# A change to a kernel

A Trainium2 kernel in Tile for eight cores. Each change is traced through the code before it is run; then its result is given, and at the end why.

## The inputs

From the reference program:

~~~python
D_MODEL = 1024
BATCH = 1
SEQ = 256
DEPTH = 2
GRID_W = 64
CTX_LEN = 256
NA_HEADS = 8
HEAD_DIM = 64
NA_WIDTH = NA_HEADS * HEAD_DIM
WIN_H_MAX = 8
WIN_W = 16
QBLK_W = 16
KBLK_W = QBLK_W + WIN_W
ROPE_THETA = 100.0
HY_WIDTH = 512
HY_ORDER = 2
HY_SHORT = 3
HY_BANDS = 16
HY_EMB = 1 + 2 * HY_BANDS
HY_FILTER_HIDDEN = 64
HY_SIN_FREQ = 1.0
HY_MAX_DECAY = math.log(1e-2) / 0.3
HY_MIN_DECAY = math.log(1e-2) / 1.5
N_BRANCH = 2
IN_COLS = 3 * NA_WIDTH + (HY_ORDER + 1) * HY_WIDTH + N_BRANCH * D_MODEL
N_GROUPS = 4
EXPERTS_PER_GROUP = 8
N_EXPERTS = N_GROUPS * EXPERTS_PER_GROUP
TOP_K = 2
D_EXPERT = 256
EPS = 1e-6
F32 = jnp.float32
kernel_name = 'hybrid_natten_hyena_hmoe_block'
_drawn_inputs = setup_float32
def setup_float32(seed: int = 0) -> dict:
    key = jax.random.key(0)
    ks = list(jax.random.split(key, 40))
    cnt = [0]
    def nrm(shape, scale):
        k = ks[cnt[0]]
        cnt[0] += 1
        return scale * jax.random.normal(k, shape, F32)
    D = D_MODEL
    G, E, F = N_GROUPS, EXPERTS_PER_GROUP, D_EXPERT
    return {
        'x': nrm((BATCH, SEQ, D), 1.0),
        'c': nrm((BATCH, D), 1.0),
        'ctx': nrm((BATCH, CTX_LEN, D), 1.0),
        'c_ctx': nrm((D,), 1.0),
        'ada_w': nrm((DEPTH, D, 6 * D), 0.5 * D ** -0.5),
        'ada_b': nrm((DEPTH, 6 * D), 0.02),
        'norm_mix': 1.0 + nrm((DEPTH, D), 0.05),
        'norm_ffn': 1.0 + nrm((DEPTH, D), 0.05),
        'w_in': nrm((DEPTH, D, IN_COLS), D ** -0.5),
        'q_norm': 1.0 + nrm((DEPTH, HEAD_DIM), 0.05),
        'k_norm': 1.0 + nrm((DEPTH, HEAD_DIM), 0.05),
        'rpb': nrm((DEPTH, NA_HEADS, 2 * WIN_H_MAX - 1, 2 * WIN_W - 1), 0.1),
        'short_w': nrm((DEPTH, HY_SHORT, (HY_ORDER + 1) * HY_WIDTH), 0.5),
        'short_b': nrm((DEPTH, (HY_ORDER + 1) * HY_WIDTH), 0.02),
        'flt_w1': nrm((DEPTH, HY_EMB, HY_FILTER_HIDDEN), HY_EMB ** -0.5),
        'flt_b1': nrm((DEPTH, HY_FILTER_HIDDEN), 0.1),
        'flt_w2': nrm((DEPTH, HY_FILTER_HIDDEN, HY_FILTER_HIDDEN), HY_FILTER_HIDDEN ** -0.5),
        'flt_b2': nrm((DEPTH, HY_FILTER_HIDDEN), 0.1),
        'flt_w3': nrm((DEPTH, HY_FILTER_HIDDEN, 2 * HY_ORDER * HY_WIDTH), HY_FILTER_HIDDEN ** -0.5),
        'hy_skip': nrm((DEPTH, HY_ORDER, HY_WIDTH), 1.0),
        'w_br_a': nrm((DEPTH, NA_WIDTH, D), NA_WIDTH ** -0.5),
        'w_br_b': nrm((DEPTH, HY_WIDTH, D), HY_WIDTH ** -0.5),
        'w_out': nrm((DEPTH, D, D), D ** -0.5),
        'w_group': nrm((DEPTH, D, G), D ** -0.5),
        'b_group': nrm((DEPTH, G), 0.01),
        'w_router': nrm((DEPTH, D, G * E), D ** -0.5),
        'b_router': nrm((DEPTH, G * E), 0.01),
        'moe_w1': nrm((DEPTH, G, E, D, F), D ** -0.5),
        'moe_w3': nrm((DEPTH, G, E, D, F), D ** -0.5),
        'moe_w2': nrm((DEPTH, G, E, F, D), F ** -0.5),
    }
def setup_float32(seed=0):
    import zlib
    import numpy as np
    out = dict(_drawn_inputs(seed))
    spreads = {}
    factors = {'q_norm': 8.0,
     'k_norm': 8.0,
     'rpb': 23.03,
     'short_b': 6.476,
     'flt_b1': 5.444,
     'flt_b2': 4.581,
     'b_group': 7.448,
     'b_router': 5.667}
    for name, (base, spread) in spreads.items():
        noise = np.random.default_rng([zlib.crc32(name.encode()), seed]).standard_normal(out[name].shape)
        drawn = base * np.exp(spread * noise) if base else spread * noise
        out[name] = jnp.asarray(drawn.astype(out[name].dtype))
    for name, factor in factors.items():
        out[name] = (out[name] * factor).astype(out[name].dtype)
    return out
def setup_inputs():
    return {k: jnp.asarray(v).astype(jnp.bfloat16) for k, v in setup_float32(0).items()}
~~~

## The kernel

This version passes the check below. Parts that the changes do not touch are left out, as marked.

~~~python
import math
import numpy as np
import ml_dtypes
import concourse.bass as bass
from concourse import mybir
from concourse.kernels.custom_comms.mesh import tile_mesh_allgather_device, tile_mesh_alltoall_device
BF = mybir.dt.bfloat16
HF = mybir.dt.float16
F32 = mybir.dt.float32
U32 = mybir.dt.uint32
ACT = mybir.ActivationFunctionType
ALU = mybir.AluOpType
AX = mybir.AxisListType
G = [list(range(8))]
EPS = 1e-6
CORES = ("core_a", "core_b", "hbm")
def input_shard_spec():
    return {
        "ada_w": (None, None, CORES),
        "ada_b": (None, CORES),
        "rpb": (None, CORES, None, None),
        "moe_w1": (None, None, CORES, None, None),
        "moe_w3": (None, None, CORES, None, None),
        "moe_w2": (None, None, CORES, None, None),
    }
def _consts():
# ... lines 27 to 31 left out
    C, S = np.cos(ang), np.sin(ang)
# ... lines 33 to 51 left out
    for h, ps in enumerate((rows, cols)):
# ... lines 53 to 62 left out
    m = np.tile(m[::-1], (2, 4))
    c["mask"] = np.broadcast_to(m[:, None], (128, 2, 256)).astype(bf)
    sel = np.zeros((32, 8, 4, 128))
    for r in range(8):
# ... lines 67 to 69 left out
    for h in range(2):
        fl[h * 64:h * 64 + 64, h * 64:h * 64 + 64] = np.eye(64)[::-1]
    c["flip"] = fl.astype(bf)
    c["sel"] = sel.astype(np.float16)
    c["identh"] = np.eye(128).astype(np.float16)
    c["identb"] = np.eye(128).astype(bf)
    io = np.broadcast_to(np.arange(32, dtype=np.float32), (128, 32))
    c["fpack"] = np.concatenate([np.eye(128), io], 1).astype(np.float32)
    c["bpack"] = np.concatenate([c["dftf"].reshape(128, -1), c["dfti"].reshape(128, -1), c["flip"], c["mask"].reshape(128, -1)], 1)
    for k in ("dftf", "dfti", "flip", "mask"):
        del c[k]
    return c
def kernel(tc, ins, outs):
    nc = tc.nc
    out = outs[0]
    V, A, PE, GP, SP = nc.vector, nc.scalar, nc.tensor, nc.gpsimd, nc.sync
    C = {k: nc.inline_tensor(v, name="c_" + k) for k, v in _consts().items()}
    pid = SP.partition_id()
    from contextlib import ExitStack
    es = ExitStack()
    const = es.enter_context(tc.sbuf_pool(name="const", bufs=1))
    wp = es.enter_context(tc.sbuf_pool(name="wp", bufs=1))
    big = es.enter_context(tc.sbuf_pool(name="big", bufs=1))
    wk = es.enter_context(tc.sbuf_pool(name="wk", bufs=1))
    psp = es.enter_context(tc.psum_pool(name="psp", bufs=8))
    def ps(shape, dt=F32):
        return psp.tile(shape, dt, name="ps", tag="ps")
    def ct(shape, dt, name):
        return const.tile(shape, dt, name=name)
    def load_const(name, shape, dt, eng):
        t = ct(shape, dt, "k_" + name)
        eng.dma_start(out=t[:], in_=C[name][:])
        return t
    def gate(dst, src):
        GP.tensor_copy(dst, src)
    W = {}
    ENG = mybir.EngineType
# ... lines 107 to 109 left out
    def load_ada(l, after=None):
        t = wp.tile([128, 8, 768], BF, name="ada%d" % l, tag="wo")
        if after is not None:
            gate(t[0:1, 0, 0:1], after)
        for q in range(2):
            SP.dma_start(out=t[:, q * 4:(q + 1) * 4, :], in_=ins["ada_w"][l, q * 512:(q + 1) * 512, :].rearrange("(k p) c -> p k c", p=128))
        W["ada", l] = t
    def win_piece(l, g):
        src = ins["w_in"][l].rearrange("(k p) c -> p k c", p=128)
        t = W["win", l]
        if g < 6:
            SP.dma_start(out=t[:, :, g * 64:(g + 1) * 64], in_=src[:, :, bass.ds(pid * 64 + g * 512, 64)])
        else:
            g -= 6
            SP.dma_start(out=t[:, :, 384 + g * 128:512 + g * 128], in_=src[:, :, bass.ds(pid * 128 + 3072 + g * 1024, 128)])
    def alloc_win(l):
        W["win", l] = wp.tile([128, 8, 640], BF, name="win%d" % l, tag="win")
    def rsqrt(x, shape, nm):
        y = wk.tile(shape, F32, name="rq" + nm, tag="rq" + nm)
        t = wk.tile(shape, F32, name="rt" + nm, tag="rt" + nm)
        I32 = mybir.dt.int32
        V.tensor_scalar(t[:].bitcast(I32), x.bitcast(I32), 1, None, ALU.logical_shift_right)
        V.tensor_scalar(y[:].bitcast(I32), t[:].bitcast(I32), -1.0, 1597463007.0, ALU.mult, ALU.add)
        for _ in range(2):
            V.tensor_tensor(t[:], y[:], y[:], ALU.mult)
            V.scalar_tensor_tensor(t[:], t[:], -0.5, x, ALU.mult, ALU.mult)
            V.scalar_tensor_tensor(y[:], t[:], 1.5, y[:], ALU.add, ALU.mult)
        return y
    rowsA = ct([32, 128], BF, "rowsA")
    rowsB = ct([64, 128], BF, "rowsB")
    V.memset(rowsB[:], 0.0)
    onesb = ct([128, 128], BF, "onesb")
    V.memset(onesb[:], 1.0)
    onesf = ct([128, 128], F32, "onesf")
    V.memset(onesf[:], 1.0)
    SP.dma_start(out=rowsA[0:8, :], in_=ins["c"][0].rearrange("(k p) -> k p", p=128))
    A.dma_start(out=rowsA[8:16, :], in_=ins["c_ctx"].rearrange("(k p) -> k p", p=128))
    identb = load_const("identb", [128, 128], BF, A)
    A.dma_start(out=rowsA[16:28, :], in_=ins["ada_b"].rearrange("l (j p) -> (l j) p", p=128))
    xt = []
    for s, nm in enumerate(("x", "ctx")):
        t = big.tile([128, 2, 1024], BF, name="xt%d" % s, tag=("yp0", "cwb")[s])
        SP.dma_start(out=t[:], in_=ins[nm][0].rearrange("(i p) d -> p i d", p=128))
        xt.append(t)
    load_ada(0)
    zT = load_const("zT", [33, 256], F32, GP)
    fw1 = ct([33, 2, 64], BF, "fw1b")
    GP.dma_start(out=fw1[:], in_=ins["flt_w1"].rearrange("l k c -> k l c"))
    GP.dma_start(out=rowsB[48:50, 0:64], in_=ins["flt_b1"][:, :])
    GP.dma_start(out=rowsB[50:52, 0:64], in_=ins["flt_b2"][:, :])
    GP.dma_start(out=rowsB[0:16, :], in_=ins["norm_mix"].rearrange("l (k p) -> (l k) p", p=128))
    GP.dma_start(out=rowsB[16:32, :], in_=ins["norm_ffn"].rearrange("l (k p) -> (l k) p", p=128))
    fw2 = ct([64, 2, 64], BF, "fw2b")
    GP.dma_start(out=fw2[:], in_=ins["flt_w2"].rearrange("l k c -> k l c"))
    identh = load_const("identh", [128, 128], HF, GP)
    swr = ins["short_w"].rearrange("l k c -> (l k) c")
    for row, c0, off in ((32, 0, 0), (32, 64, 512), (38, 64, 1024)):
        SP.dma_start(out=rowsB[row:row + 6, c0:c0 + 64], in_=swr[:, bass.ds(pid * 64 + off, 64)])
    for row, c0, off in ((44, 0, 0), (44, 64, 512), (46, 64, 1024)):
        SP.dma_start(out=rowsB[row:row + 2, c0:c0 + 64], in_=ins["short_b"][:, bass.ds(pid * 64 + off, 64)])
    alloc_win(0)
    for g in range(3):
        win_piece(0, g)
    fw3 = ct([64, 2, 4, 64], BF, "fw3b")
    for l in range(2):
        SP.dma_start(out=fw3[:, l], in_=ins["flt_w3"][l].rearrange("k (a c) -> k a c", a=4)[:, :, bass.ds(pid * 64, 64)])
    pA = ps([128, 32], BF)
    PE.transpose(pA[:, 0:28], rowsA[0:28, :], identb[0:28, 0:28])
    TA = ct([128, 28], F32, "TA")
    V.tensor_copy(TA[:], pA[:, 0:28])
    th = ct([128, 16], F32, "cth")
    A.activation(th[:], TA[:, 0:16], ACT.Tanh, scale=0.5)
    V.tensor_scalar(th[:], th[:], 1.0, 0.5, ALU.add, ALU.mult)
    csil = ct([128, 2, 8], BF, "csil")
    V.tensor_tensor(csil[:].rearrange("p s k -> p (s k)"), th[:], TA[:, 0:16], ALU.mult)
    MA, MOD = {}, {}
    def mod_gather(l):
        mc = ct([128, 6, 2], F32, "modc%d" % l)
        for h in range(2):
            p = ps([128, 6, 2])
            for j in range(6):
                for k in range(4):
                    PE.matmul(p[:, j], W["ada", l][:, h * 4 + k, j * 128:(j + 1) * 128], csil[:, :, h * 4 + k], start=(k == 0), stop=(k == 3))
            V.tensor_tensor(mc[:], p[:], mc[:] if h else TA[:, 16 + 6 * l:22 + 6 * l].unsqueeze(2).to_broadcast([128, 6, 2]), ALU.add)
        ma = ct([128, 8, 12], F32, "moda%d" % l)
        tile_mesh_allgather_device(tc, ma[:], mc[:].rearrange("p j s -> p (j s)"), "R p f -> S p R f", replica_groups=G)
        MA[l] = ma
    def mod_finish(l):
        m = MA[l][:].rearrange("p r (j s) -> p (r j) s", s=2)
        r = {}
        for w, (ish, isc, nm) in enumerate(((0, 1, "1"), (3, 4, "2"))):
            a = ct([128, 8, 2], F32, "A%s%d" % (nm, l))
            V.scalar_tensor_tensor(a[:], m[:, isc * 8:isc * 8 + 8, :], 1.0,
                                   TB[:, w * 16 + l * 8:w * 16 + l * 8 + 8].unsqueeze(2).to_broadcast([128, 8, 2]), ALU.add, ALU.mult)
            r["A" + nm] = a[:]
            r["B" + nm] = m[:, ish * 8:ish * 8 + 8, :]
            if l == 0 and w == 0:
                yield r
        g1 = ct([128, 8, 2], F32, "G1h%d" % l)
        V.tensor_scalar(g1[:], m[:, 16:24, :], 0.5, None, ALU.mult)
        r["G1"] = g1[:]
        r["G2"] = m[:, 40:48, :]
        MOD[l] = r
        yield r
    fw1f = ct([33, 2, 64], F32, "fw1f")
    V.tensor_copy(fw1f[:], fw1[:])
    fw2f = ct([64, 2, 64], F32, "fw2f")
    V.tensor_copy(fw2f[:], fw2[:])
    pB = ps([128, 64], BF)
    PE.transpose(pB[:, 0:52], rowsB[0:52, :], identb[0:52, 0:52])
    TB = ct([128, 52], F32, "TB")
    V.tensor_copy(TB[:], pB[:, 0:52])
    FH = ct([64, 2, 256], F32, "FH")
    def filter_hidden(j, dst, rhs):
        w = (fw1f, fw2f)[j]
        p = ps([64, 2, 256])
        for l in range(2):
            PE.matmul(p[:, l], w[:, l, :], rhs(l), start=True, stop=True)
        x = wk.tile([64, 2, 256], F32, name="fx", tag="u1")
        for l in range(2):
            V.tensor_scalar(x[:, l], p[:, l], TB[0:64, 48 + 2 * j + l:49 + 2 * j + l], None, ALU.add)
        km = big.tile([64, 2, 256], F32, name="fk", tag="nxa")
        MG = 12582912.0
        V.tensor_scalar(km[:], x[:], 1.0 / (2 * math.pi), MG, ALU.mult, ALU.add)
        V.tensor_scalar(km[:], km[:], MG, -2 * math.pi, ALU.subtract, ALU.mult)
        V.tensor_tensor(x[:], x[:], km[:], ALU.add)
        V.tensor_scalar(x[:], x[:], 3.1415925, -3.1415925, ALU.min, ALU.max)
        A.activation(dst[:], x[:], ACT.Sin)
    filter_hidden(0, FH, lambda l: zT[:])
    xh = big.tile([128, 8, 2, 256], HF, name="xh", tag="ev")
    def x_scale(s):
        ss0 = ct([128, 2], F32, "ss0%d" % s)
        for i in range(2):
            sq = wk.tile([128, 1024], BF, name="sq0", tag="sq0", bufs=2)
            A.activation(sq[:], xt[s][:, i, :], ACT.Square, accum_out=ss0[:, i:i + 1])
        V.tensor_scalar(ss0[:], ss0[:], 1.0 / 1024, EPS, ALU.mult, ALU.add)
        rs0 = rsqrt(ss0[:], [128, 2], "0")
        xns = []
        for i in range(2):
            xn = wk.tile([128, 1024], HF, name="xn0", tag="xn0", bufs=2)
            V.tensor_scalar(xn[:], xt[s][:, i, :], rs0[:, i:i + 1], None, ALU.mult)
            xns.append(xn)
        return xns
    def x_turn(s, xns):
        for i in range(2):
            pt = ps([128, 8, 128], HF)
            for k in range(8):
                PE.transpose(pt[:, k, :], xns[i][:, k * 128:(k + 1) * 128], identh[:])
            if i == 0:
                V.tensor_copy(xh[:, :, s, i * 128:(i + 1) * 128], pt[:])
            else:
                A.copy(xh[:, :, s, i * 128:(i + 1) * 128], pt[:])
    x_turn(0, x_scale(0))
    filter_hidden(1, FH, lambda l: FH[:, l, :])
    xn1 = x_scale(1)
    mod_gather(0)
    x_turn(1, xn1)
    fpack = load_const("fpack", [128, 160], F32, GP)
    identf, iota = fpack[:, 0:128], fpack[:, 128:160]
    rope = load_const("rope", [128, 2, 2, 2, 64], F32, GP)
    gnb = ct([128, 2, 2, 64], BF, "gnb")
    GP.dma_start(out=gnb[:, :, 0, :], in_=ins["q_norm"][:, :].partition_broadcast(128))
    GP.dma_start(out=gnb[:, :, 1, :], in_=ins["k_norm"][:, :].partition_broadcast(128))
    wr = ct([128, 2, 8, 36], BF, "wr")
    br = ct([64, 2, 36], BF, "br")
    gnf = ct([128, 2, 2, 64], F32, "gnf")
    mf0 = mod_finish(0)
    m0 = next(mf0)
    h0 = big.tile([128, 8, 2, 256], HF, name="h0", tag="h0")
    for s in range(2):
        for k in range(8):
            a, b = m0["A1"][:, k, s:s + 1], m0["B1"][:, k, s:s + 1]
            if k % 8 in (1, 4, 6):
                A.activation(h0[:, k, s, :], xh[:, k, s, :], ACT.Identity, scale=a, bias=b)
            else:
                V.tensor_scalar(h0[:, k, s, :], xh[:, k, s, :], a, b, ALU.mult, ALU.add)
    pro.close()
    next(mf0)
    V.tensor_scalar(gnf[:, :, 0, :], gnb[:, :, 0, :], 0.125, None, ALU.mult)
    V.tensor_copy(gnf[:, :, 1, :], gnb[:, :, 1, :])
    gate(W["win", 0][0:1, 0, 192:193], MA[0][0:1, 0, 0:1])
    for g in range(3, 6):
        win_piece(0, g)
    bpack = load_const("bpack", [128, 2688], BF, SP)
    dftf = bpack[:, 0:1024].rearrange("p (a i f) -> p a i f", a=2, i=2)
    dfti = bpack[:, 1024:2048].rearrange("p (a i f) -> p a i f", a=2, i=2)
    flip = bpack[:, 2048:2176]
    mask = bpack[:, 2176:2688].rearrange("p (i c) -> p i c", i=2)
    decay = ct([128, 2, 2, 64], F32, "decay")
    SP.dma_start(out=decay[:], in_=C["decay"][:, :, :, bass.ds(pid * 64, 64)])
    skip = ct([128, 2, 2, 64], BF, "skip")
    SP.dma_start(out=skip[:].rearrange("p l o c -> p (l o) c"),
                 in_=ins["hy_skip"].rearrange("l o c -> (l o) c")[:, bass.ds(pid * 64, 64)].partition_broadcast(128))
    for g in range(6, 8):
        win_piece(0, g)
    def load_bias(l):
        bias = ct([128, 2, 256], BF, "bias%d" % l)
        rp = ins["rpb"]
        for qr in range(4):
            i, h = qr // 2, qr % 2
            base = rp[l, 0, 0, 0:1]
            src = bass.AP(base.tensor, base.offset + (7 - qr) * 31 + 15 - 63, [[1, 64], [31, 4], [1, 64]])
            SP.dma_start(out=bias[h * 64:(h + 1) * 64, i, :].rearrange("p (r c) -> p r c", r=4), in_=src)
        V.tensor_tensor(bias[:], bias[:], mask, ALU.min)
        W["bias", l] = bias
    load_bias(0)
    xo = big.tile([64, 1024], BF, name="xo", tag="yr1")
    SP.dma_start(out=xo[0:32, :], in_=ins["x"][0, bass.ds(pid * 32, 32), :])
    SP.dma_start(out=xo[32:64, :], in_=ins["ctx"][0, bass.ds(pid * 32, 32), :])
    def load_wab(l):
        wab = wp.tile([128, 8, 1024], BF, name="wab%d" % l, tag="wab")
        SP.dma_start(out=wab[0:64], in_=ins["w_br_a"][l].rearrange("(r p) d -> p r d", p=64))
        SP.dma_start(out=wab[64:128], in_=ins["w_br_b"][l].rearrange("(r p) d -> p r d", p=64))
        W["wab", l] = wab
    def load_wo(l, after=None):
        wo = wp.tile([128, 8, 1024], BF, name="wo%d" % l, tag="wo")
        for q in range(2):
            if after is not None and q == 0:
                gate(wo[0:1, 0, 0:1], after)
            SP.dma_start(out=wo[:, q * 4:(q + 1) * 4, :], in_=ins["w_out"][l, q * 512:(q + 1) * 512, :].rearrange("(k p) d -> p k d", p=128))
        W["wo", l] = wo
    def load_w13(l, e, after=None):
        for nm in ("w1", "w3"):
            w = wp.tile([128, 8, 256], BF, name="%s_%d_%d" % (nm, l, e), tag=nm, bufs=4)
            if after is not None and nm == "w1":
                gate(w[0:1, 0, 0:1], after)
            SP.dma_start(out=w[:], in_=ins["moe_" + nm][l, e, 0].rearrange("(k p) f -> p k f", p=128))
            W[nm, l, e] = w
    def load_w2(l, e, after=None):
        w2 = wp.tile([128, 2, 1024], BF, name="w2_%d_%d" % (l, e), tag="w2", bufs=4)
        if after is not None:
            gate(w2[0:1, 0, 0:1], after)
        SP.dma_start(out=w2[:], in_=ins["moe_w2"][l, e, 0].rearrange("(k p) d -> p k d", p=128))
        W["w2", l, e] = w2
    load_wab(0)
    load_wo(0)
    for l in range(2):
        GP.dma_start(out=wr[:, l, :, 0:4], in_=ins["w_group"][l].rearrange("(k p) c -> p k c", p=128))
        GP.dma_start(out=wr[:, l, :, 4:36], in_=ins["w_router"][l].rearrange("(k p) c -> p k c", p=128))
    GP.dma_start(out=br[:, :, 0:4], in_=ins["b_group"][:, :].partition_broadcast(64))
    GP.dma_start(out=br[:, :, 4:36], in_=ins["b_router"][:, :].partition_broadcast(64))
    selt = ct([32, 4, 128], HF, "selt")
    SP.dma_start(out=selt[:], in_=C["sel"][:, bass.ds(pid, 1), :, :].rearrange("p o g c -> p (o g) c"))
    FK = {}
    def filter_rest(l):
        w3 = ct([64, 256], F32, "fw3%d" % l)
        V.tensor_copy(w3[:], fw3[:, l].rearrange("p a c -> p (a c)"))
        h2 = FH[:, l]
        p3 = ps([128, 2, 2, 128])
        for i in range(2):
            PE.matmul(p3[:, i], h2[:, i * 128:(i + 1) * 128], w3[:], start=True, stop=True)
        hh = wk.tile([128, 2, 2, 2, 64], F32, name="fhh", tag="u1")
        for o in range(2):
            V.tensor_tensor(hh[:, :, :, o, :], p3[:].rearrange("p l d (o c) -> p l d o c", o=2)[:, :, :, o, :], decay[:], ALU.mult)
        ab = big.tile([128, 2, 2, 128], F32, name="fab", tag="nxa")
        A.activation(ab[:].rearrange("p l d c -> p (l d c)"), hh[:].rearrange("p l d o c -> p (l d o c)"), ACT.Abs)
        pn = ps([128, 128])
        for i in range(4):
            PE.matmul(pn[:], onesf[:], ab[:, i // 2, i % 2], start=(i == 0), stop=(i == 3))
        inv = big.tile([128, 128], F32, name="finv", tag="finv")
        V.tensor_scalar(inv[:], pn[:], EPS, None, ALU.add)
        V.reciprocal(inv[:], inv[:])
        SD = big.tile([128, 2, 2, 128], BF, name="fsd", tag="nsq")
        h4 = hh[:].rearrange("p l d o c -> p l d (o c)")
        GP.tensor_tensor(SD[:, 0], h4[:, :, 0], h4[:, :, 1], ALU.add)
        V.tensor_tensor(SD[:, 1], h4[:, :, 0], h4[:, :, 1], ALU.subtract)
        K = ct([128, 2, 2, 2, 64], F32, "K%d" % l)
        Kv = K[:].rearrange("p a j o c -> p a j (o c)")
        pk = ps([128, 2, 2, 128])
        for a in range(2):
            for j in range(2):
                for i in range(2):
                    PE.matmul(pk[:, a, j], dftf[:, a, i, j * 128:(j + 1) * 128], SD[:, a, i], start=(i == 0), stop=(i == 1))
        V.tensor_tensor(K[:].rearrange("p a j o c -> p (a j) (o c)"), pk[:].rearrange("p a j c -> p (a j) c"),
                        inv[:].unsqueeze(1).to_broadcast([128, 4, 128]), ALU.mult)
        GP.tensor_tensor(Kv[:, 0], Kv[:, 0], skip[:, l].rearrange("p o c -> p (o c)").unsqueeze(1).to_broadcast([128, 2, 128]), ALU.add)
        FK[l] = K
    xres = big.tile([128, 8, 2, 32], F32, name="xres")
    ard = big.tile([128, 8, 2, 64], BF, name="ard")
    GP.memset(ard[:], 0.0)
    hev = None
    for l in range(2):
        last = l == 1
        ns = 1 if last else 2
        T = 32 * ns
        N = 8 * T
        win = W["win", l]
        if l == 0:
            def hl(k, s, i):
                return h0[:, k, s, i * 128:(i + 1) * 128]
            def hr(k):
                return h0[:, k, :, :]
        else:
            hc = big.tile([128, 8, 2, 8, 32], HF, name="hc", tag="h0")
            for k in range(8):
                (V.tensor_copy if k % 2 == 0 else A.copy)(hc[:, k], hev[:, :, k].rearrange("p r s t -> p s r t"))
            def hl(k, s, i):
                return hc[:, k, s, 4 * i:4 * i + 4, :].rearrange("p r t -> p (r t)")
            def hr(k):
                return hev[:, :, k, 0, :]
        ah = big.tile([128, 8, ns, 32], BF, name="ah%d" % l, tag="ah")
        gs = big.tile([128, 8, 2, ns, 32], BF, name="gs%d" % l, tag="gs")
        gr = big.tile([128, 8, 2, ns * 32], BF, name="gr%d" % l, tag="gr")
        HV = {}
        def hyena_proj():
            scf = TB[:, 32:48]
            pu = ps([128, ns, 256])
            for k in range(8):
                PE.matmul(pu[:].rearrange("p s t -> p (s t)"), win[:, k, 192:320], hr(k), start=(k == 0), stop=(k == 7))
            pu2 = ps([128, ns, 256])
            for k in range(8):
                PE.matmul(pu2[64:128].rearrange("p s t -> p (s t)"), win[:, k, 320:384], hr(k), start=(k == 0), stop=(k == 7))
            u1 = big.tile([128, ns, 256], F32, name="u1_%d" % l, tag="u1")
            u1b = big.tile([64, ns, 256], BF, name="u1b_%d" % l, tag="u1b")
            u2 = big.tile([128, ns, 256], F32, name="u2_%d" % l, tag="u2")
            for (dst, src, sl, lo) in ((u1, pu, 0, 0), (u2, pu2, 1, 64)):
                tap = lambda i: TB[lo:, 32 + sl * 6 + l * 3 + i:33 + sl * 6 + l * 3 + i]
                A.activation(dst[lo:], src[lo:], ACT.Identity, scale=tap(1), bias=TB[lo:, 44 + sl * 2 + l:45 + sl * 2 + l])
                V.scalar_tensor_tensor(dst[lo:, :, 1:256], src[lo:, :, 0:255], tap(0), dst[lo:, :, 1:256], ALU.mult, ALU.add)
                V.scalar_tensor_tensor(dst[lo:, :, 0:255], src[lo:, :, 1:256], tap(2), dst[lo:, :, 0:255], ALU.mult, ALU.add)
                if sl == 0:
                    A.copy(u1b[:], u1[0:64])
            HV["u"] = (u1, u1b, u2)
        def hyena():
            u1, u1b, u2 = HV["u"]
            K = FK[l]
            z, zlo = u1b, 0
            for o in range(2):
                pz = ps([128, 2, ns, 64], BF)
                for i in range(2):
                    for s in range(ns):
                        PE.transpose(pz[:, i, s, :], z[zlo:zlo + 64, s, i * 128:(i + 1) * 128], identb[zlo:zlo + 64, zlo:zlo + 64])
                zt = wk.tile([128, 2, ns, 64], BF, name="zt", tag="zt")
                A.copy(zt[:], pz[:])
                yield
                pf = ps([128, 2, 2, ns, 64])
                for j in range(2):
                    for a in range(2):
                        for i in range(2):
                            PE.matmul(pf[:, j, a].rearrange("p s c -> p (s c)"), dftf[:, a, i, j * 128:(j + 1) * 128],
                                      zt[:, i].rearrange("p s c -> p (s c)"), start=(i == 0), stop=(i == 1))
                yield
                prod = wk.tile([128, 2, 2, 2, ns, 64], BF, name="prod", tag="prod")
                for ka in range(2):
                    V.tensor_tensor(prod[:, ka].rearrange("p j a s c -> p j (a s) c"), pf[:].rearrange("p j a s c -> p j (a s) c"),
                                    K[:, ka, :, o, :].unsqueeze(2).to_broadcast([128, 2, 2 * ns, 64]), ALU.mult)
                    yield
                XW = wk.tile([128, 2, 2, ns, 64], BF, name="XW", tag="XW")
                V.tensor_tensor(XW[:, 0], prod[:, 0, :, 0], prod[:, 1, :, 1], ALU.subtract)
                V.tensor_tensor(XW[:, 1], prod[:, 1, :, 0], prod[:, 0, :, 1], ALU.add)
                yield
                pc = ps([128, ns, 256])
                for s in range(ns):
                    n = 0
                    for a in range(2):
                        for j in range(2):
                            PE.matmul(pc[64:128, s, :], XW[:, a, j, s, :], dfti[:, a, j, :], start=(n == 0), stop=(n == 3))
                            n += 1
                yield
                if o == 0:
                    z1 = wk.tile([128, ns, 256], BF, name="z1", tag="z1")
                    V.tensor_tensor(z1[64:128], pc[64:128], u1[64:128], ALU.mult)
                    z, zlo = z1, 64
                else:
                    for s in range(ns):
                        V.tensor_tensor(ah[64:128, :, s, :], pc[64:128, s, :].rearrange("p (a t) -> p a t", t=32),
                                        u2[64:128, s, :].rearrange("p (a t) -> p a t", t=32), ALU.mult)
                yield
        AT = {}
        def qkv():
            pq = ps([128, 2, 2, 128])
            pv = ps([128, 2, 2, 64])
            for s in range(2):
                for i in range(2):
                    for k in range(8):
                        PE.matmul(pq[:, s, i, :], hl(k, s, i), win[:, k, 0:128], start=(k == 0), stop=(k == 7))
                    for k in range(8):
                        PE.matmul(pv[:, s, i, :], hl(k, s, i), win[:, k, 128:192], start=(k == 0), stop=(k == 7))
            AT["p"] = (pq, pv)
        def attn_norm():
            pq, pv = AT["p"]
            pf = pq[:].rearrange("p s i (a d) -> p (s i a) d", a=2)
            sq = wk.tile([128, 8, 64], F32, name="sqk", tag="sq0", bufs=2)
            A.activation(sq[:], pf, ACT.Square)
            v = big.tile([128, 2, 2, 64], BF, name="v%d" % l, tag="v")
            A.copy(v[:], pv[:])
            ss = wk.tile([128, 8], F32, name="ssk", tag="ssk")
            V.tensor_reduce(ss[:], sq[:], AX.X, ALU.add)
            V.tensor_scalar(ss[:], ss[:], 1.0 / 64, EPS, ALU.mult, ALU.add)
            yield
            rs = rsqrt(ss[:], [128, 8], "k")
            yield
            qn = wk.tile([128, 8, 64], F32, name="qn", tag="xn0", bufs=2)
            V.tensor_tensor(qn[:], pf, rs[:].unsqueeze(2).to_broadcast([128, 8, 64]), ALU.mult)
            qnv = qn[:].rearrange("p (s i a) d -> p s i (a d)", s=2, i=2)
            gn = gnf[:, l].rearrange("p a d -> p (a d)").unsqueeze(1).to_broadcast([128, 2, 128])
            q0 = wk.tile([128, 2, 2, 64], F32, name="q0", tag="q0")
            V.tensor_tensor(q0[:].rearrange("p i a d -> p i (a d)"), qnv[:, 0], gn, ALU.mult)
            q1 = wk.tile([128, 2, 2, 64], HF, name="q1", tag="q1")
            GP.tensor_tensor(q1[:].rearrange("p i a d -> p i (a d)"), qnv[:, 1], gn, ALU.mult)
            yield
            r1 = wk.tile([128, 2, 2, 64], F32, name="r1", tag="r1")
            r2 = wk.tile([128, 2, 2, 64], F32, name="r2", tag="r2")
            rot = wk.tile([128, 2, 2, 64], HF, name="rot", tag="rot")
            pl = wk.tile([128, 2, 64], HF, name="qpl", tag="qpl")
            A.copy(pl[:], q0[:, :, 0, :])
            GP.tensor_tensor(r1[:], q0[:], rope[:, 0], ALU.mult)
            h5 = lambda t: t.rearrange("p i a (h b j) -> p (i a h) b j", h=2, b=2)
# ... lines 518 to 526 left out
            t1 = wk.tile([64, 4, 128], HF, name="qkT1", tag="qkT1")
# ... lines 528 to 534 left out
            t0 = wk.tile([64, 6, 128], HF, name="qkT0", tag="qkT0")
# ... lines 536 to 538 left out
        def attn_soft():
# ... lines 540 to 543 left out
            for s in range(ns):
                nk = 4 if s == 0 else 2
                Pm = wk.tile([128, 2, 128 * nk], HF, name="Pm%d" % s, tag=("sq0", "Pm1")[s], bufs=(2, 1)[s])
                for i in range(2):
                    S = ps([128, 128 * nk])
# ... lines 549 to 554 left out
                    mx = wk.tile([128, 1], F32, name="mx", tag="mx", bufs=4)
                    V.tensor_reduce(mx[:], S[:], AX.X, ALU.max, negate=True)
                    sm = wk.tile([128, 1], F32, name="sm", tag="sm", bufs=4)
# ... lines 558 to 560 left out
                    V.tensor_scalar(Pm[:, i, :], Pm[:, i, :], sm[:], None, ALU.mult)
                    yield
                pT = ps([128, nk, 2, 128], HF)
                for i in range(2):
                    for k in range(nk):
                        PE.transpose(pT[:, k, i, :], Pm[:, i, k * 128:(k + 1) * 128], identh[:])
                PT = wk.tile([128, nk, 2, 128], HF, name="PT%d" % s, tag=("xn0", "PT1")[s], bufs=(2, 1)[s])
                V.tensor_copy(PT[:, 0:nk // 2], pT[:, 0:nk // 2])
                A.copy(PT[:, nk // 2:], pT[:, nk // 2:])
                yield
                po = ps([64, 256])
                for k in range(nk):
                    vt = v[:, k // 2, k % 2, :] if s == 0 else v[:, 1, k, :]
                    PE.matmul(po[:], vt, PT[:, k].rearrange("p i t -> p (i t)"), start=(k == 0), stop=(k == nk - 1))
                A.copy(ah[0:64, :, s, :], po[:].rearrange("p (a t) -> p a t", t=32))
                yield
        def gates():
            for g in range(2):
                p = ps([128, ns, 8, 32])
                for k in range(8):
                    PE.matmul(p[:].rearrange("p s a t -> p (s a t)"), win[:, k, 384 + g * 128:512 + g * 128], hr(k), start=(k == 0), stop=(k == 7))
                A.activation(gs[:, :, g], p[:].rearrange("p s a t -> p a s t"), ACT.Tanh, scale=0.5)
            tile_mesh_alltoall_device(tc, gr[:].rearrange("p r g t -> p r (g t)"), gs[:].rearrange("p r g s t -> p r (g s t)"), replica_groups=G)
        def weave(*gens):
            gens = list(gens)
            while gens:
                for g in list(gens):
                    try:
                        next(g)
                    except StopIteration:
                        gens.remove(g)
        def chain(*gens):
            for g in gens:
                yield from g()
        if l == 0:
            qkv()
            hyena_proj()
            filter_rest(0)
            gates()
            weave(chain(attn_norm, attn_soft), hyena())
            pt = ps([128, 8, 64], BF)
            for k in range(8):
                PE.transpose(pt[:, k, :], xo[:, k * 128:(k + 1) * 128], identb[0:64, 0:64])
            V.tensor_copy(xres[:].rearrange("p k s t -> p k (s t)"), pt[:])
        else:
            hyena_proj()
            gates()
            qkv()
            weave(hyena(), chain(attn_norm, attn_soft))
        ar = big.tile([128, 8, T], BF, name="ar%d" % l, tag="ar")
        tile_mesh_alltoall_device(tc, ar[:], ah[:].rearrange("p r s t -> p r (s t)"), replica_groups=G)
        if l == 0:
            load_w13(0, 0, ar[0:1, 0, 0:1])
            load_w13(0, 1)
        V.tensor_copy(ard[0:64, :, 0, 0:T], ar[0:64])
        A.copy(ard[64:128, :, 1, 0:T], ar[64:128])
        wab, wo = W["wab", l], W["wo", l]
        y = big.tile([128, 8, T], BF, name="y%d" % l, tag="y")
        for hf in range(2):
# ... lines 620 to 623 left out
            for d2 in range(2):
                dd = slice(hf * 4 + d2 * 2, hf * 4 + d2 * 2 + 2)
                yab = wk.tile([128, 2, 2, T], BF, name="yab", tag="yab", bufs=2)
# ... lines 627 to 632 left out
        if l == 0:
            xr = xres
        else:
            xr = big.tile([128, 8, 1, 32], F32, name="xr1")
            GP.tensor_copy(xr[:], xres[:, :, 0:1, :])
        def bc(ap, k0=0, k1=8, st=ns):
            return ap[:, k0:k1, 0:st].rearrange("p k s -> p (k s)").unsqueeze(2).to_broadcast([128, (k1 - k0) * st, 32]) if st == 2 \
                else ap[:, k0:k1, 0:1].to_broadcast([128, k1 - k0, 32])
        def fl(ap):
            return ap.rearrange("p k s t -> p (k s) t")
        def resid(p, g, k0=0, k1=8):
            tmp = wk.tile([128, (k1 - k0) * ns, 32], F32, name="rtmp", tag="u1", bufs=1)
            V.tensor_tensor(tmp[:], p.rearrange("p k (s t) -> p (k s) t", t=32), bc(g, k0, k1), ALU.mult)
            V.tensor_tensor(fl(xr[:, k0:k1]), fl(xr[:, k0:k1]), tmp[:], ALU.add)
        def norm(a, b, dst, nst):
            sq = big.tile([128, 8, nst * 32], BF, name="nsq", tag="nsq")
            A.activation(sq[:], xr[:].rearrange("p k s t -> p k (s t)"), ACT.Square)
            pn = ps([128, nst * 32])
            for k in range(8):
                PE.matmul(pn[:], onesb[:], sq[:, k, :], start=(k == 0), stop=(k == 7))
            xa = big.tile([128, 8 * nst, 32], F32, name="nxa", tag="nxa")
            V.tensor_tensor(xa[:], fl(xr[:]), bc(a, 0, 8, nst), ALU.mult)
            ms = wk.tile([128, nst * 32], F32, name="nms", tag="nms")
            V.tensor_scalar(ms[:], pn[:], 1.0 / 1024, EPS, ALU.mult, ALU.add)
            rs = rsqrt(ms[:], [128, nst * 32], "n%d" % nst)
            V.tensor_tensor(xa[:].rearrange("p (k s) t -> p k (s t)", s=nst), xa[:].rearrange("p (k s) t -> p k (s t)", s=nst),
                            rs[:].unsqueeze(1).to_broadcast([128, 8, nst * 32]), ALU.mult)
            V.tensor_tensor(fl(dst[:]), xa[:], bc(b, 0, 8, nst), ALU.add)
        resid(po[:], MOD[l]["G1"])
        h2 = big.tile([128, 8, ns, 32], HF, name="h2_%d" % l, tag="h2")
        norm(MOD[l]["A2"], MOD[l]["B2"], h2, ns)
        ev = big.tile([128, 8, 8, T], HF, name="ev%d" % l, tag="ev")
# ... lines 665 to 667 left out
        for k in range(8):
            PE.matmul(pl_[:], h2[:, k].rearrange("p s t -> p (s t)"), wr[:, l, k, :], start=(k == 0), stop=(k == 7))
        def rt(shape, dt, nm):
            return wk.tile(shape, dt, name="r_" + nm, tag="r_" + nm, bufs=1)
        g8 = rt([T, 8], F32, "g8")
        GP.memset(g8[:], -1e30)
        lg = rt([T, 36], F32, "lg")
# ... lines 675 to 711 left out
        cwa = big.tile([32, 8, T], HF, name="cwa%d" % l, tag="cwa")
        tile_mesh_allgather_device(tc, cwa[:], cwT[:], "R p f -> S p R f", replica_groups=G)
        cwb = big.tile([128, 4, N], BF, name="cwb%d" % l, tag="cwb")
# ... lines 715 to 730 left out
        hid = big.tile([128, 4, 2, N], BF, name="hid%d" % l, tag="h0")
        for e in range(4):
            w1, w3 = W["w1", l, e], W["w3", l, e]
            for f in range(2):
# ... lines 735 to 739 left out
                sa = wk.tile([128, N], BF, name="sa", tag=("XW", "z1")[f])
                A.activation(sa[:], p1[:], ACT.Tanh, scale=0.5)
                sb = wk.tile([128, N], BF, name="sb", tag=("Pm1", "PT1")[f])
                V.scalar_tensor_tensor(sb[:], sa[:], 1.0, p1[:], ALU.add, ALU.mult)
                sc = wk.tile([128, N], BF, name="scw", tag=("r1", "r2")[f])
# ... lines 745 to 751 left out
        DP = ((0, 5), (5, 8))
        pxs = []
        for hf, (d0, d1) in enumerate(DP):
            nd = d1 - d0
            yr = big.tile([128, 8, nd, T], BF, name="yr%d_%d" % (l, hf), tag="yr%d" % hf)
            yp = big.tile([128, 8, nd, T], BF, name="yp%d_%d" % (l, hf), tag="yp%d" % hf)
# ... lines 758 to 772 left out
        if not last:
            h1 = big.tile([128, 8, 2, 32], HF, name="h1n", tag="h2")
            norm(MOD[1]["A1"], MOD[1]["B1"], h1, 2)
            hev = big.tile([128, 8, 8, 2, 32], HF, name="hev", tag="ev")
# ... lines 777 to 784 left out
        else:
            of = big.tile([32, 1024], BF, name="of", tag="yp1")
# ... lines 787 to 791 left out
            oa = wp.tile([32, 8, 1024], BF, name="oa", tag="wab")
# ... lines 793 to 796 left out
~~~

## The check

Each version is built for the chip and then run in the instruction-level simulator with its race detector on. The run must end, and the outputs must be finite and agree with the reference within bounds. A version can fail by a data race, a semaphore race, a deadlock, NaN or inf, wrong values, a read of memory that it has not written, or a refusal by the build. The simulator fills memory that was never written with NaN and refuses most reads of bytes that still belong to an earlier tile. Tile gives a tile its slot at its first write; tiles of one tag take their slots in the order in which the code first writes them, while other ready work may be reordered; a deadlock over slots is found when the kernel is built.

## Change 1, to the kernel above

~~~diff
--- before.py
+++ after.py
@@ -75,8 +75,8 @@
     c["identb"] = np.eye(128).astype(bf)
     io = np.broadcast_to(np.arange(32, dtype=np.float32), (128, 32))
     c["fpack"] = np.concatenate([np.eye(128), io], 1).astype(np.float32)
-    c["bpack"] = np.concatenate([c["dftf"].reshape(128, -1), c["dfti"].reshape(128, -1), c["flip"], c["mask"].reshape(128, -1)], 1)
-    for k in ("dftf", "dfti", "flip", "mask"):
+    c["bpack"] = np.concatenate([c["dfti"].reshape(128, -1), c["flip"], c["mask"].reshape(128, -1)], 1)
+    for k in ("dfti", "flip", "mask"):
         del c[k]
     return c
 def kernel(tc, ins, outs):
@@ -124,17 +124,8 @@
             SP.dma_start(out=t[:, :, 384 + g * 128:512 + g * 128], in_=src[:, :, bass.ds(pid * 128 + 3072 + g * 1024, 128)])
     def alloc_win(l):
         W["win", l] = wp.tile([128, 8, 640], BF, name="win%d" % l, tag="win")
-    def rsqrt(x, shape, nm):
-        y = wk.tile(shape, F32, name="rq" + nm, tag="rq" + nm)
-        t = wk.tile(shape, F32, name="rt" + nm, tag="rt" + nm)
-        I32 = mybir.dt.int32
-        V.tensor_scalar(t[:].bitcast(I32), x.bitcast(I32), 1, None, ALU.logical_shift_right)
-        V.tensor_scalar(y[:].bitcast(I32), t[:].bitcast(I32), -1.0, 1597463007.0, ALU.mult, ALU.add)
-        for _ in range(2):
-            V.tensor_tensor(t[:], y[:], y[:], ALU.mult)
-            V.scalar_tensor_tensor(t[:], t[:], -0.5, x, ALU.mult, ALU.mult)
-            V.scalar_tensor_tensor(y[:], t[:], 1.5, y[:], ALU.add, ALU.mult)
-        return y
+    def rsqrt(dst, mean):
+        GP.tensor_scalar(dst, mean, EPS, -0.5, ALU.add, ALU.pow)
     rowsA = ct([32, 128], BF, "rowsA")
     rowsB = ct([64, 128], BF, "rowsB")
     V.memset(rowsB[:], 0.0)
@@ -155,13 +146,14 @@
     zT = load_const("zT", [33, 256], F32, GP)
     fw1 = ct([33, 2, 64], BF, "fw1b")
     GP.dma_start(out=fw1[:], in_=ins["flt_w1"].rearrange("l k c -> k l c"))
-    GP.dma_start(out=rowsB[48:50, 0:64], in_=ins["flt_b1"][:, :])
-    GP.dma_start(out=rowsB[50:52, 0:64], in_=ins["flt_b2"][:, :])
-    GP.dma_start(out=rowsB[0:16, :], in_=ins["norm_mix"].rearrange("l (k p) -> (l k) p", p=128))
-    GP.dma_start(out=rowsB[16:32, :], in_=ins["norm_ffn"].rearrange("l (k p) -> (l k) p", p=128))
+    fb = ct([64, 2, 2], BF, "fb")
+    for j in range(2):
+        GP.dma_start(out=fb[:, j, :], in_=ins["flt_b%d" % (j + 1)].rearrange("l p -> p l"), allow_slow_non_contiguous=True)
     fw2 = ct([64, 2, 64], BF, "fw2b")
     GP.dma_start(out=fw2[:], in_=ins["flt_w2"].rearrange("l k c -> k l c"))
     identh = load_const("identh", [128, 128], HF, GP)
+    GP.dma_start(out=rowsB[0:16, :], in_=ins["norm_mix"].rearrange("l (k p) -> (l k) p", p=128))
+    GP.dma_start(out=rowsB[16:32, :], in_=ins["norm_ffn"].rearrange("l (k p) -> (l k) p", p=128))
     swr = ins["short_w"].rearrange("l k c -> (l k) c")
     for row, c0, off in ((32, 0, 0), (32, 64, 512), (38, 64, 1024)):
         SP.dma_start(out=rowsB[row:row + 6, c0:c0 + 64], in_=swr[:, bass.ds(pid * 64 + off, 64)])
@@ -173,6 +165,9 @@
     fw3 = ct([64, 2, 4, 64], BF, "fw3b")
     for l in range(2):
         SP.dma_start(out=fw3[:, l], in_=ins["flt_w3"][l].rearrange("k (a c) -> k a c", a=4)[:, :, bass.ds(pid * 64, 64)])
+    decay = ct([128, 2, 2, 64], F32, "decay")
+    SP.dma_start(out=decay[:], in_=C["decay"][:, :, :, bass.ds(pid * 64, 64)])
+    dftf = load_const("dftf", [128, 2, 2, 256], BF, SP)
     pA = ps([128, 32], BF)
     PE.transpose(pA[:, 0:28], rowsA[0:28, :], identb[0:28, 0:28])
     TA = ct([128, 28], F32, "TA")
@@ -213,57 +208,59 @@
         yield r
     fw1f = ct([33, 2, 64], F32, "fw1f")
     V.tensor_copy(fw1f[:], fw1[:])
+    fbf = ct([64, 2, 2], F32, "fbf")
+    V.tensor_copy(fbf[:], fb[:])
     fw2f = ct([64, 2, 64], F32, "fw2f")
-    V.tensor_copy(fw2f[:], fw2[:])
-    pB = ps([128, 64], BF)
-    PE.transpose(pB[:, 0:52], rowsB[0:52, :], identb[0:52, 0:52])
-    TB = ct([128, 52], F32, "TB")
-    V.tensor_copy(TB[:], pB[:, 0:52])
     FH = ct([64, 2, 256], F32, "FH")
-    def filter_hidden(j, dst, rhs):
+    def filter_hidden(j, rhs):
         w = (fw1f, fw2f)[j]
         p = ps([64, 2, 256])
         for l in range(2):
             PE.matmul(p[:, l], w[:, l, :], rhs(l), start=True, stop=True)
         x = wk.tile([64, 2, 256], F32, name="fx", tag="u1")
         for l in range(2):
-            V.tensor_scalar(x[:, l], p[:, l], TB[0:64, 48 + 2 * j + l:49 + 2 * j + l], None, ALU.add)
+            V.tensor_scalar(x[:, l], p[:, l], fbf[:, j, l:l + 1], None, ALU.add)
         km = big.tile([64, 2, 256], F32, name="fk", tag="nxa")
         MG = 12582912.0
         V.tensor_scalar(km[:], x[:], 1.0 / (2 * math.pi), MG, ALU.mult, ALU.add)
         V.tensor_scalar(km[:], km[:], MG, -2 * math.pi, ALU.subtract, ALU.mult)
         V.tensor_tensor(x[:], x[:], km[:], ALU.add)
         V.tensor_scalar(x[:], x[:], 3.1415925, -3.1415925, ALU.min, ALU.max)
-        A.activation(dst[:], x[:], ACT.Sin)
-    filter_hidden(0, FH, lambda l: zT[:])
+        return x
+    fx0 = filter_hidden(0, lambda l: zT[:])
     xh = big.tile([128, 8, 2, 256], HF, name="xh", tag="ev")
-    def x_scale(s):
-        ss0 = ct([128, 2], F32, "ss0%d" % s)
-        for i in range(2):
-            sq = wk.tile([128, 1024], BF, name="sq0", tag="sq0", bufs=2)
-            A.activation(sq[:], xt[s][:, i, :], ACT.Square, accum_out=ss0[:, i:i + 1])
-        V.tensor_scalar(ss0[:], ss0[:], 1.0 / 1024, EPS, ALU.mult, ALU.add)
-        rs0 = rsqrt(ss0[:], [128, 2], "0")
-        xns = []
-        for i in range(2):
-            xn = wk.tile([128, 1024], HF, name="xn0", tag="xn0", bufs=2)
-            V.tensor_scalar(xn[:], xt[s][:, i, :], rs0[:, i:i + 1], None, ALU.mult)
-            xns.append(xn)
-        return xns
-    def x_turn(s, xns):
-        for i in range(2):
-            pt = ps([128, 8, 128], HF)
-            for k in range(8):
-                PE.transpose(pt[:, k, :], xns[i][:, k * 128:(k + 1) * 128], identh[:])
-            if i == 0:
-                V.tensor_copy(xh[:, :, s, i * 128:(i + 1) * 128], pt[:])
-            else:
-                A.copy(xh[:, :, s, i * 128:(i + 1) * 128], pt[:])
-    x_turn(0, x_scale(0))
-    filter_hidden(1, FH, lambda l: FH[:, l, :])
-    xn1 = x_scale(1)
+    ss0 = ct([128, 4], F32, "ss0")
+    for n in range(4):
+        sq = wk.tile([128, 1024], BF, name="sq0", tag="sq0", bufs=2)
+        A.activation(sq[:], xt[n // 2][:, n % 2, :], ACT.Square, scale=1.0 / 32, accum_out=ss0[:, n:n + 1])
+        if n % 2:
+            rsqrt(ss0[:, n - 1:n + 1], ss0[:, n - 1:n + 1])
+    A.activation(FH[:], fx0[:], ACT.Sin)
+    def x_scale(n):
+        xn = wk.tile([128, 1024], HF, name="xn0", tag="xn0", bufs=2)
+        V.tensor_scalar(xn[:], xt[n // 2][:, n % 2, :], ss0[:, n:n + 1], None, ALU.mult)
+        pt = ps([128, 8, 128], HF)
+        for k in range(8):
+            PE.transpose(pt[:, k, :], xn[:, k * 128:(k + 1) * 128], identh[:])
+        return pt
+    def x_turn(n, pt):
+        (V.tensor_copy if n % 2 == 0 else A.copy)(xh[:, :, n // 2, (n % 2) * 128:(n % 2 + 1) * 128], pt[:])
+    p0, p1 = x_scale(0), x_scale(1)
+    V.tensor_copy(fw2f[:], fw2[:])
+    x_turn(0, p0)
+    x_turn(1, p1)
+    p2 = x_scale(2)
+    fx1 = None
     mod_gather(0)
-    x_turn(1, xn1)
+    p3 = x_scale(3)
+    x_turn(2, p2)
+    x_turn(3, p3)
+    pB = ps([128, 64], BF)
+    PE.transpose(pB[:, 0:48], rowsB[0:48, :], identb[0:48, 0:48])
+    TB = ct([128, 48], F32, "TB")
+    V.tensor_copy(TB[:], pB[:, 0:48])
+    fx1 = filter_hidden(1, lambda l: FH[:, l, :])
+    A.activation(FH[:], fx1[:], ACT.Sin)
     fpack = load_const("fpack", [128, 160], F32, GP)
     identf, iota = fpack[:, 0:128], fpack[:, 128:160]
     rope = load_const("rope", [128, 2, 2, 2, 64], F32, GP)
@@ -290,13 +287,10 @@
     gate(W["win", 0][0:1, 0, 192:193], MA[0][0:1, 0, 0:1])
     for g in range(3, 6):
         win_piece(0, g)
-    bpack = load_const("bpack", [128, 2688], BF, SP)
-    dftf = bpack[:, 0:1024].rearrange("p (a i f) -> p a i f", a=2, i=2)
-    dfti = bpack[:, 1024:2048].rearrange("p (a i f) -> p a i f", a=2, i=2)
-    flip = bpack[:, 2048:2176]
-    mask = bpack[:, 2176:2688].rearrange("p (i c) -> p i c", i=2)
-    decay = ct([128, 2, 2, 64], F32, "decay")
-    SP.dma_start(out=decay[:], in_=C["decay"][:, :, :, bass.ds(pid * 64, 64)])
+    bpack = load_const("bpack", [128, 1664], BF, SP)
+    dfti = bpack[:, 0:1024].rearrange("p (a i f) -> p a i f", a=2, i=2)
+    flip = bpack[:, 1024:1152]
+    mask = bpack[:, 1152:1664].rearrange("p (i c) -> p i c", i=2)
     skip = ct([128, 2, 2, 64], BF, "skip")
     SP.dma_start(out=skip[:].rearrange("p l o c -> p (l o) c"),
                  in_=ins["hy_skip"].rearrange("l o c -> (l o) c")[:, bass.ds(pid * 64, 64)].partition_broadcast(128))
@@ -343,11 +337,6 @@
         W["w2", l, e] = w2
     load_wab(0)
     load_wo(0)
-    for l in range(2):
-        GP.dma_start(out=wr[:, l, :, 0:4], in_=ins["w_group"][l].rearrange("(k p) c -> p k c", p=128))
-        GP.dma_start(out=wr[:, l, :, 4:36], in_=ins["w_router"][l].rearrange("(k p) c -> p k c", p=128))
-    GP.dma_start(out=br[:, :, 0:4], in_=ins["b_group"][:, :].partition_broadcast(64))
-    GP.dma_start(out=br[:, :, 4:36], in_=ins["b_router"][:, :].partition_broadcast(64))
     selt = ct([32, 4, 128], HF, "selt")
     SP.dma_start(out=selt[:], in_=C["sel"][:, bass.ds(pid, 1), :, :].rearrange("p o g c -> p (o g) c"))
     FK = {}
@@ -490,14 +479,13 @@
             pq, pv = AT["p"]
             pf = pq[:].rearrange("p s i (a d) -> p (s i a) d", a=2)
             sq = wk.tile([128, 8, 64], F32, name="sqk", tag="sq0", bufs=2)
-            A.activation(sq[:], pf, ACT.Square)
+            A.activation(sq[:], pf, ACT.Square, scale=0.125)
             v = big.tile([128, 2, 2, 64], BF, name="v%d" % l, tag="v")
             A.copy(v[:], pv[:])
             ss = wk.tile([128, 8], F32, name="ssk", tag="ssk")
             V.tensor_reduce(ss[:], sq[:], AX.X, ALU.add)
-            V.tensor_scalar(ss[:], ss[:], 1.0 / 64, EPS, ALU.mult, ALU.add)
-            yield
-            rs = rsqrt(ss[:], [128, 8], "k")
+            rs = wk.tile([128, 8], F32, name="rsk", tag="rsk")
+            rsqrt(rs[:], ss[:])
             yield
             qn = wk.tile([128, 8, 64], F32, name="qn", tag="xn0", bufs=2)
             V.tensor_tensor(qn[:], pf, rs[:].unsqueeze(2).to_broadcast([128, 8, 64]), ALU.mult)
@@ -574,12 +562,17 @@
                     PE.matmul(po[:], vt, PT[:, k].rearrange("p i t -> p (i t)"), start=(k == 0), stop=(k == nk - 1))
                 A.copy(ah[0:64, :, s, :], po[:].rearrange("p (a t) -> p a t", t=32))
                 yield
-        def gates():
+        def gates(lead):
+            for _ in range(lead):
+                yield
             for g in range(2):
                 p = ps([128, ns, 8, 32])
                 for k in range(8):
+                    if k == 4:
+                        yield
                     PE.matmul(p[:].rearrange("p s a t -> p (s a t)"), win[:, k, 384 + g * 128:512 + g * 128], hr(k), start=(k == 0), stop=(k == 7))
                 A.activation(gs[:, :, g], p[:].rearrange("p s a t -> p a s t"), ACT.Tanh, scale=0.5)
+                yield
             tile_mesh_alltoall_device(tc, gr[:].rearrange("p r g t -> p r (g t)"), gs[:].rearrange("p r g s t -> p r (g s t)"), replica_groups=G)
         def weave(*gens):
             gens = list(gens)
@@ -596,17 +589,27 @@
             qkv()
             hyena_proj()
             filter_rest(0)
-            gates()
-            weave(chain(attn_norm, attn_soft), hyena())
+            weave(chain(attn_norm, attn_soft), hyena(), gates(4))
             pt = ps([128, 8, 64], BF)
             for k in range(8):
                 PE.transpose(pt[:, k, :], xo[:, k * 128:(k + 1) * 128], identb[0:64, 0:64])
             V.tensor_copy(xres[:].rearrange("p k s t -> p k (s t)"), pt[:])
         else:
             hyena_proj()
-            gates()
             qkv()
-            weave(hyena(), chain(attn_norm, attn_soft))
+            weave(hyena(), chain(attn_norm, attn_soft), gates(2))
+        if l == 0:
+            gate(wr[0:1, 0, 0, 0:1], gs[0:1, 0, 0, 0, 0:1])
+            gate(wr[0:1, 0, 0, 4:5], gs[0:1, 0, 0, 0, 0:1])
+            gate(wr[0:1, 1, 0, 0:1], gs[0:1, 0, 0, 0, 0:1])
+            gate(wr[0:1, 1, 0, 4:5], gs[0:1, 0, 0, 0, 0:1])
+            gate(br[0:1, 0, 0:1], gs[0:1, 0, 0, 0, 0:1])
+            gate(br[0:1, 0, 4:5], gs[0:1, 0, 0, 0, 0:1])
+            for q in range(2):
+                GP.dma_start(out=wr[:, q, :, 0:4], in_=ins["w_group"][q].rearrange("(k p) c -> p k c", p=128))
+                GP.dma_start(out=wr[:, q, :, 4:36], in_=ins["w_router"][q].rearrange("(k p) c -> p k c", p=128))
+            GP.dma_start(out=br[:, :, 0:4], in_=ins["b_group"][:, :].partition_broadcast(64))
+            GP.dma_start(out=br[:, :, 4:36], in_=ins["b_router"][:, :].partition_broadcast(64))
         ar = big.tile([128, 8, T], BF, name="ar%d" % l, tag="ar")
         tile_mesh_alltoall_device(tc, ar[:], ah[:].rearrange("p r s t -> p r (s t)"), replica_groups=G)
         if l == 0:
@@ -646,15 +649,14 @@
             V.tensor_tensor(fl(xr[:, k0:k1]), fl(xr[:, k0:k1]), tmp[:], ALU.add)
         def norm(a, b, dst, nst):
             sq = big.tile([128, 8, nst * 32], BF, name="nsq", tag="nsq")
-            A.activation(sq[:], xr[:].rearrange("p k s t -> p k (s t)"), ACT.Square)
+            A.activation(sq[:], xr[:].rearrange("p k s t -> p k (s t)"), ACT.Square, scale=1.0 / 32)
             pn = ps([128, nst * 32])
             for k in range(8):
                 PE.matmul(pn[:], onesb[:], sq[:, k, :], start=(k == 0), stop=(k == 7))
             xa = big.tile([128, 8 * nst, 32], F32, name="nxa", tag="nxa")
             V.tensor_tensor(xa[:], fl(xr[:]), bc(a, 0, 8, nst), ALU.mult)
-            ms = wk.tile([128, nst * 32], F32, name="nms", tag="nms")
-            V.tensor_scalar(ms[:], pn[:], 1.0 / 1024, EPS, ALU.mult, ALU.add)
-            rs = rsqrt(ms[:], [128, nst * 32], "n%d" % nst)
+            rs = wk.tile([128, nst * 32], F32, name="nms", tag="nms")
+            rsqrt(rs[:], pn[:])
             V.tensor_tensor(xa[:].rearrange("p (k s) t -> p k (s t)", s=nst), xa[:].rearrange("p (k s) t -> p k (s t)", s=nst),
                             rs[:].unsqueeze(1).to_broadcast([128, 8, nst * 32]), ALU.mult)
             V.tensor_tensor(fl(dst[:]), xa[:], bc(b, 0, 8, nst), ALU.add)
~~~

### Trace

1. The diff by hunk.
- `_consts`: `dftf` leaves `bpack`, which shrinks from 2688 to 1664 columns, and stays as its own constant.
- `rsqrt`: the VectorE integer-trick routine becomes one `GP.tensor_scalar(dst, mean, EPS, -0.5, ALU.add, ALU.pow)`.
- Filter biases move from `rowsB` rows 48:52 to `fb`, loaded transposed; the norm row loads move later.
- `decay` and `dftf` load earlier on SP.
- `filter_hidden` returns `x`; `TB` becomes 48 wide and is built later; x scaling is unrolled over `n` with `ss0` [128, 4].
- `bpack` slices are renumbered; the `wr` and `br` loads move behind gates.
- `attn_norm`: `Square` with `scale=0.125`, new tag `rsk`.
- `gates` becomes a generator with a lead, woven in.
- `norm`: `Square` with `scale=1.0 / 32`, then `rsqrt(rs[:], pn[:])`.

2. `bpack` offsets. `dfti` 0:1024, `flip` 1024:1152 and `mask` 1152:1664 give 1024 + 128 + 512 = 1664, the declared width. `dftf` survives the `del` loop, so `C["dftf"]` exists. `load_const("dftf", [128, 2, 2, 256], BF, SP)` holds 1024 elements per partition, as the old slice did. The constant's own shape and dtype are set in a left-out part of `_consts`. The readers index `dftf[:, a, i, j * 128:(j + 1) * 128]`, which fits the tile.

3. Filter biases. Does `fbf[:, j, l:l + 1]` hold the right value? `fb[:, j, :]` receives `flt_b1` or `flt_b2` as "l p -> p l", so partition p, column l holds b[l, p]. `V.tensor_copy(fbf[:], fb[:])` comes before `fx0 = filter_hidden(0, ...)`. Old `TB[0:64, 48 + 2 * j + l]` was the same number. The 2-byte scattered elements are slow but carry `allow_slow_non_contiguous=True`.

4. `TB` at 48 columns. The highest reader is `44 + sl * 2 + l` = 47 for sl = 1, l = 1, bounded by 48. `mod_finish` reads `TB[:, w * 16 + l * 8: ...]`, at most 32, and its generator first advances at `m0 = next(mf0)`, after `TB` is written. `mod_gather` itself uses `TA` only. All 48 columns are covered.

5. `FH` and tag "u1". `fx0` sits in "u1" until `A.activation(FH[:], fx0[:], ACT.Sin)`. The second call allocates another "u1" tile afterwards and reads `FH`; the second Sin then overwrites `FH`. Both dependencies are on tile accesses, which Tile tracks, and `fx0` has its last reader before `fx1` is first written in code order. No circular wait shows.

6. x scaling, n = 0, 1, 2, 3. Squares with scale 1/32 give sum(x²)/1024, the mean. At n = 1 `rsqrt` works on `ss0[:, 0:2]`, at n = 3 on `ss0[:, 2:4]`; each column is written by its `accum_out` first. `rsqrt` adds EPS, then raises to -0.5. Operands are fp32 SBUF, so GpSimd reaches them. The two "xn0" slots: n = 2 reuses the slot of n = 0, whose reader is eight transposes already written in code. `x_turn(0)` uses n // 2 = 0 and columns 0:128; `x_turn(3)` uses s = 1, columns 128:256. The live `pt` tiles number at most two or three of eight PSUM slots, plus the tiles of `mod_gather`. Correct.

7. `attn_norm`: 0.125² = 1/64, so `ss` is the mean of 64 squares. `rsqrt(rs[:], ss[:])` reads `ss`, a `wk` tile in SBUF. Legal for GpSimd. The remainder of the generator is partly left out and its printed readers take `rs[:]` as before.

8. `gates(lead)`. With lead 4 in layer 0, four bare yields come first, then for g = 0 four matmuls, a yield, four more and Tanh. Could interleaving break an accumulation group? `p` is its own PSUM tile, and two live tiles never share a bank, so another group's start flag clears other bits. `win` and `hr` stay valid through `weave`. The all-to-all is issued when the generator finishes, inside `weave`, and `gr` is read later. Both layers drive it to the end, since `weave` loops until `gens` is empty.

9. `wr` and `br` gates. `gs` in `gate(wr[0:1, 0, 0, 0:1], gs[0:1, 0, 0, 0, 0:1])` was written by the Tanh in `weave`. Each gated element is then overwritten by a following DMA: 0:4 and 4:36 for both layers, 0:4 and 4:36 for `br`. The first reader of `wr` is the router matmul after `norm`. Fully written in time.

10. `norm` mean. `sq` holds (x/32)², and `onesb` sums 128 partitions over 8 k, giving the mean. The old code evacuated it with `V.tensor_scalar(ms[:], pn[:], 1.0 / 1024, EPS, ...)` on VectorE. The new line is `rsqrt(rs[:], pn[:])`, with `pn = ps([128, nst * 32])`. `ps` allocates from `psp`, which is `tc.psum_pool`, so `pn` is in PSUM. Inside, `GP.tensor_scalar(dst, mean, ...)` names `mean = pn` explicitly on `nc.gpsimd`.

11. Is a PSUM input legal there? The Trainium skill's PSUM page states that GpSimd can neither read nor write PSUM, and that any GpSimd op with a PSUM operand fails the compiler's verifier. The engine is fixed by `GP`, not chosen by Tile, so no rerouting moves it to VectorE. No copy to SBUF lies between the matmuls and the call. `norm` runs in layer 0 at `norm(MOD[l]["A2"], MOD[l]["B2"], h2, ns)`, unconditionally, so the instruction is always emitted.

12. Weighing. Steps 2 to 9 close; the one fault is step 11, and it holds on every schedule because it concerns the operand's memory and not timing. It is met at build, before any simulated access. The forecast is that the build refuses the GpSimd `tensor_scalar` reading `pn` from PSUM.

Verdict before the run: the build refuses it (chance of passing: 3 in 100).

### Result

The version was refused by the build.

~~~text
AssertionError: tensor_scalar on nc.gpsimd: op0=add and op1=pow must each be one of bypass, add, subtract, mult, max, min, is_equal, is_gt, is_ge, is_le, is_lt, the Pool engine's TENSOR_SCALAR op set (neuron-cc: NCC_IXCG966 "Instruction engine check failed (Pool)"; a bit-vector op pair is a Vector-engine-only form there, NCC_IBIR766). not_equal and the bit-vector ops run on nc.vector.tensor_scalar; divide, pow, mod and abs_max on neither engine's tensor_scalar
~~~

## Trying a fix

The message rejects the pair op0=add, op1=pow of a `tensor_scalar` on `nc.gpsimd`: `pow` is outside the Pool set, and on neither engine's `tensor_scalar`. The changed body of `rsqrt`, `GP.tensor_scalar(dst, mean, EPS, -0.5, ALU.add, ALU.pow)`, is the only printed `pow`. Its first call is in the `ss0` loop at n = 1, on SBUF operands, so the refusal comes before `norm` is reached; step 11's PSUM operand `pn` is a second fault in the same line. This repair forms (mean + EPS)^-0.5 without `pow`, on an engine that reads PSUM, also where `dst` and `mean` are the same slice. The bit-vector shift is a Vector form, so the former seed and two Newton rounds return inside the new two-argument helper. That mends all three printed calls; the new scaling of the squares stays.

~~~diff
--- before.py
+++ after.py
@@ -126,5 +126,15 @@
         W["win", l] = wp.tile([128, 8, 640], BF, name="win%d" % l, tag="win")
     def rsqrt(dst, mean):
-        GP.tensor_scalar(dst, mean, EPS, -0.5, ALU.add, ALU.pow)
+        I32 = mybir.dt.int32
+        n = dst.shape[1]
+        x = wk.tile([128, n], F32, name='rx', tag='rx')
+        t = wk.tile([128, n], F32, name='rt', tag='rt')
+        V.tensor_scalar(x[:], mean, EPS, None, ALU.add)
+        V.tensor_scalar(t[:].bitcast(I32), x[:].bitcast(I32), 1, None, ALU.logical_shift_right)
+        V.tensor_scalar(dst.bitcast(I32), t[:].bitcast(I32), -1.0, 1597463007.0, ALU.mult, ALU.add)
+        for _ in range(2):
+            V.tensor_tensor(t[:], dst, dst, ALU.mult)
+            V.scalar_tensor_tensor(t[:], t[:], -0.5, x[:], ALU.mult, ALU.mult)
+            V.scalar_tensor_tensor(dst, t[:], 1.5, dst, ALU.add, ALU.mult)
     rowsA = ct([32, 128], BF, "rowsA")
     rowsB = ct([64, 128], BF, "rowsB")
~~~

Every operation now has a form that the passing kernel used on VectorE, and `pn` is read there. `x` holds mean + EPS before `dst` is overwritten, so the shared slice of `ss0` is safe. The two scratch tags need at most 64 fp32 per partition each, less than the former pairs together. Each call ends its use of both, so no slot cycle shows. The remaining risk is a fault of the woven `gates` or the moved loads that the refusal hid. Chance of passing: 83 in 100.

The patched version passed the check.

The run confirms that `rsqrt` on VectorE builds and that the check accepts the version, which was not run on a chip. The patch cures the fault: no `pow` is left, and `pn` is read by an engine that has a PSUM port. It gives up the part of the change that moved this arithmetic to GpSimd in one instruction. No run tested the woven `gates` or the moved loads alone.

## Why change 1 failed

The deciding rule comes from the message: GpSimd's `tensor_scalar` has a fixed set of ALU ops, and each of the two ops must be in it, wherever the operands lie. A second rule covers the `norm` call: by the Trainium skill's PSUM page, GpSimd cannot access PSUM. The build stopped at the op set, so that refusal was not run. Before the change both were met, because the old `rsqrt` and the evacuation of `pn` ran on `V`.

On a chip. The build refuses this version, so no program exists and nothing reaches a chip.

The trace in hindsight. The forecast was right, but by a different cause: step 11 decided it on the PSUM operand, while the message objects to the op. Step 6 is right that GpSimd reaches the fp32 SBUF operands, but its closing "Correct." is false: the op set refuses the call there. Step 7, "Legal for GpSimd", is false for the same reason. Step 12, "Steps 2 to 9 close; the one fault is step 11", is false: every `rsqrt` call carries the refused op pair, and the first of them, in the `ss0` loop, comes before `norm`. In step 8, "two live tiles never share a bank" holds and decides that step. The PSUM fault is real by the skill page, and the patched version does not have it, since VectorE reads `pn`. Steps 2 and 7 rested partly on left-out lines. The check accepted the remaining hunks together with the patch.

To carry over. When arithmetic moves to GpSimd, check each ALU op against that instruction's op set on Pool as well as whether any caller passes a PSUM operand; legal memory does not make the op legal.
